# A change to a kernel

A Trainium2 kernel in Tile. Each change is traced through the code before it is run; then its result is given, and at the end why.

## The inputs

From the reference program:

~~~python
D_MODEL = 1024
BATCH = 1
SEQ = 512
DEPTH = 1
GRID_W = 64
HEAD_DIM = 64
N_Q_HEADS = 8
N_KV_HEADS = 2
GQA_GROUP = N_Q_HEADS // N_KV_HEADS
ATTN_W = N_Q_HEADS * HEAD_DIM
KV_W = N_KV_HEADS * HEAD_DIM
Q_BLOCK = 128
ROPE_THETA = 10000.0
SSD_HEAD_DIM = 64
SSD_HEADS = 8
SSD_W = SSD_HEADS * SSD_HEAD_DIM
SSD_GROUPS = 2
HEADS_PER_GROUP = SSD_HEADS // SSD_GROUPS
D_STATE = 64
D_CONV = 7
CONV_CH = SSD_W + 2 * SSD_GROUPS * D_STATE
CHUNK = 128
SPLIT_SIZES = (ATTN_W, KV_W, KV_W, SSD_W, CONV_CH, 2 * SSD_HEADS, 2 * D_MODEL)
IN_PROJ = sum(SPLIT_SIZES)
N_EXPERT_GROUPS = 4
EXPERTS_PER_GROUP = 4
N_EXPERTS = N_EXPERT_GROUPS * EXPERTS_PER_GROUP
TOP_K_IN_GROUP = 2
D_EXPERT = 512
EPS = 1e-6
kernel_name = "hybrid_gqa_ssd_hiermoe_block"
_drawn_inputs = setup_inputs
def setup_inputs(seed: int = 0) -> dict:
    key = jax.random.key(seed)
    ks = jax.random.split(key, 24)
    f32 = jnp.float32
    L = DEPTH
    def nrm(k, shape, fan_in):
        return jax.random.normal(k, shape, f32) * (fan_in ** -0.5)
    def gain(k, shape):
        return 1.0 + 0.02 * jax.random.normal(k, shape, f32)
    dt0 = jnp.exp(jax.random.uniform(ks[9], (L, 2, SSD_HEADS), f32, math.log(1e-3), math.log(1e-1)))
    dt_bias = dt0 + jnp.log(-jnp.expm1(-dt0))
    return {
        "x": jax.random.normal(ks[0], (BATCH, SEQ, D_MODEL), f32),
        "norm_mix_w": gain(ks[1], (L, D_MODEL)),
        "w_in": nrm(ks[2], (L, D_MODEL, IN_PROJ), D_MODEL),
        "b_gate": 0.02 * jax.random.normal(ks[3], (L, 2 * D_MODEL), f32),
        "q_norm_w": gain(ks[4], (L, HEAD_DIM)),
        "k_norm_w": gain(ks[5], (L, HEAD_DIM)),
        "w_attn_o": nrm(ks[6], (L, ATTN_W, D_MODEL), ATTN_W),
        "conv_w": nrm(ks[7], (L, D_CONV, CONV_CH), D_CONV),
        "conv_b": 0.02 * jax.random.normal(ks[8], (L, CONV_CH), f32),
        "dt_bias": dt_bias,
        "a_log": jnp.log(jax.random.uniform(ks[10], (L, 2, SSD_HEADS), f32, 1.0, 16.0)),
        "d_skip": 1.0 + 0.1 * jax.random.normal(ks[11], (L, SSD_HEADS), f32),
        "ssd_norm_w": gain(ks[12], (L, SSD_W)),
        "w_ssd_o": nrm(ks[13], (L, SSD_W, D_MODEL), SSD_W),
        "w_out": nrm(ks[14], (L, D_MODEL, D_MODEL), D_MODEL),
        "norm_ffn_w": gain(ks[15], (L, D_MODEL)),
        "w_router_group": nrm(ks[16], (L, D_MODEL, N_EXPERT_GROUPS), D_MODEL),
        "b_router_group": 0.01 * jax.random.normal(ks[17], (L, N_EXPERT_GROUPS), f32),
        "w_router_expert": nrm(ks[18], (L, D_MODEL, N_EXPERTS), D_MODEL),
        "b_router_expert": 0.01 * jax.random.normal(ks[19], (L, N_EXPERTS), f32),
        "w1": nrm(ks[20], (L, N_EXPERTS, D_MODEL, D_EXPERT), D_MODEL),
        "w3": nrm(ks[21], (L, N_EXPERTS, D_MODEL, D_EXPERT), D_MODEL),
        "w2": nrm(ks[22], (L, N_EXPERTS, D_EXPERT, D_MODEL), D_EXPERT),
    }
def setup_inputs(seed=0):
    import zlib
    import numpy as np
    out = dict(_drawn_inputs(seed))
    spreads = {}
    factors = {'b_gate': 4.849,
     'q_norm_w': 8.0,
     'k_norm_w': 8.0,
     'norm_ffn_w': 2.86,
     'b_router_group': 4.088,
     'b_router_expert': 8.0}
    for name, (base, spread) in spreads.items():
        noise = np.random.default_rng([zlib.crc32(name.encode()), seed]).standard_normal(out[name].shape)
        drawn = base * np.exp(spread * noise) if base else spread * noise
        out[name] = __import__('jax').numpy.asarray(drawn.astype(out[name].dtype))
    for name, factor in factors.items():
        out[name] = (out[name] * factor).astype(out[name].dtype)
    return out
~~~

## The kernel

This version passes the check below. Parts that the changes do not touch are left out, as marked.

~~~python
import math
from contextlib import ExitStack
import numpy as np
import concourse.bass as bass
import concourse.tile as tile
from concourse import mybir
from concourse._compat import with_exitstack
F32 = mybir.dt.float32
F32R = mybir.dt.float32r
BF16 = mybir.dt.bfloat16
I32 = mybir.dt.int32
AF = mybir.ActivationFunctionType
ALU = mybir.AluOpType
AX = mybir.AxisListType
PSUM = bass.MemoryType.PSUM
P = 128
S = 512
D = 1024
NT = S // P
KD = D // P
NH = 8
HD = 64
NE = 16
DE = 512
EPS = 1e-6
C_ID, C_TF, C_TB, C_TS, C_IO = 0, 128, 256, 384, 512
C_TOK = 640
C_TC = 644
C_COS = 652
C_SIN = C_COS + 256
C_N = C_SIN + 256
NB_RAW, NB_WHL = 3, 2
NA8, NA4, NA2 = 4, 8, 9
NE4, NE4B, NE4C = 16, 8, 1
NG, AHEAD = 3,2
HP = 100000
NORM_ACT = (0, 4)
SK = (2, 1, 1, 2)
SEG_ACT = 2
SSDN = 34
PSB = {"mm": 2, "sc": 3, "tp": 2, "ac": 1}
CAP, OVF = 96, 104
R_CW, R_CB, R_BG, R_SN, R_NF, R_N = 32, 74, 80, 96, 100, 108
# ... lines 44 to 66 left out
def tile_block(ctx: ExitStack, tc: tile.TileContext, x, norm_mix_w, w_in, b_gate, q_norm_w, k_norm_w,
# ... lines 68 to 71 left out
    V, A, T, G = nc.vector, nc.scalar, nc.tensor, nc.gpsimd
    x, out = x[0], out[0]
    ctx.enter_context(tc.manual_schedule(engines={nc.sync.engine}))
    cp = ctx.enter_context(tc.tile_pool(name="cp", bufs=1))
    tiny = ctx.enter_context(tc.tile_pool(name="tiny", bufs=2))
    rawp = ctx.enter_context(tc.tile_pool(name="rawp", bufs=NB_RAW))
    whl = ctx.enter_context(tc.tile_pool(name="whl", bufs=NB_WHL))
    psp = ctx.enter_context(tc.tile_pool(name="psp", bufs=2, space=PSUM))
    h2_d = tc.dram_tile([S, D], F32, name="h2_d")
    at_d = tc.dram_tile([64, P], F32, name="at_d")
    tab_d = tc.dram_tile([NE, P, 2 * NT], F32, name="tab_d")
    def bank(tag, nm):
        return psp.tile([P, 512], F32, tag=tag, name=nm, bufs=PSB[tag])
    def pool(name, side=None):
        st = ExitStack()
        p = st.enter_context(tc.tile_pool(name=name, bufs=1, side=side, reuse_waits="tile"))
        return p, st
    def alloc(pl_, tag, kb, bufs):
        def f(nm, dt=F32, pat=None, **kw):
            t_ = pl_.tile([P, kb * 256], dt, tag=tag, name=nm, bufs=bufs)
            return t_.rearrange(pat, **kw) if pat else t_
        return f
    def rsqrt(y, v, n, nm, tmp=None):
        if tmp is None:
            t = tiny.tile([P, n], I32, tag="rq_t%d" % n, name=nm + "_t")
            a = tiny.tile([P, n], F32, tag="rq_a%d" % n, name=nm + "_a")
        else:
            t, a = tmp
        V.tensor_scalar(t, v.bitcast(I32), 1, None, op0=ALU.logical_shift_right)
        V.tensor_scalar(y.bitcast(I32), t, -1, 0x5F3759DF, op0=ALU.mult, op1=ALU.add)
        for _ in range(3):
            V.tensor_tensor(a, y, y, op=ALU.mult)
            V.scalar_tensor_tensor(a, a, -0.5, v, op0=ALU.mult, op1=ALU.mult)
            V.scalar_tensor_tensor(y, a, 1.5, y, op0=ALU.add, op1=ALU.mult)
    def split(hi, lo, src):
        A.activation(hi, src, AF.Copy)
        V.tensor_tensor(lo, src, hi.bitcast(F32), op=ALU.subtract)
    wpools, wcount = [whl], [0]
    r4 = alloc(rawp, "raw", 4, NB_RAW)
    def hl_pair(nm):
        wp = wpools[wcount[0] % len(wpools)]
        wcount[0] += 1
        return [wp.tile([P, 1024], F32R, tag=x_, name=nm + "_" + x_) for x_ in ("hi", "lo")]
    def wsplit(raw, k, n, nm, after=None):
        hi, lo = [t_[:, :k * n].rearrange("p (k n) -> p k n", k=k) for t_ in hl_pair(nm)]
        if after:
            with tc.issue_after(after[0].ins):
                A.activation(hi, raw, AF.Copy)
            with tc.issue_after(after[1].ins):
                V.tensor_tensor(lo, raw, hi.bitcast(F32), op=ALU.subtract)
        else:
            with tc.high_priority(HP):
                split(hi, lo, raw)
        return hi, lo
    def piece(k, n, nm, parts):
        raw = rawp.tile([P, 1024], F32, tag="raw", name=nm + "_r")[:, :k * n].rearrange("p (k n) -> p k n", k=k)
        for (a, b, s) in parts:
            nc.sync.dma_start(raw[:, :, a:b], s)
        return wsplit(raw, k, n, nm)
    def mm3(ps, lh, ll, rh, rl, first, last):
        T.matmul(ps, lhsT=lh, rhs=rh, start=first, stop=False)
        T.matmul(ps, lhsT=lh, rhs=rl, start=False, stop=False)
        T.matmul(ps, lhsT=ll, rhs=rh, start=False, stop=last)
    gp, gp_x = pool("gp")
    g8 = alloc(gp, "g8", 8, 4)
# ... lines 137 to 141 left out
    a4 = alloc(ap1, "a4", 4, NA4)
    def a2(nm, dt=F32, pat=None, **kw):
        t_ = ap1.tile([P, 520], dt, tag="a2", name=nm, bufs=NA2)[:, 0:512]
        return t_.rearrange(pat, **kw) if pat else t_
# ... lines 146 to 150 left out
    w_in_v = w_in[0].rearrange("(k p) f -> p k f", p=P)
    xts, kvraw = [], []
    def load_x(t):
        xt = xp2[t // 2][:, t % 2, :]
        nc.sync.dma_start(xt, x[t * P:(t + 1) * P, :])
        xts.append(xt)
    KV_K = (0, 3, 6, 8)
# ... lines 158 to 160 left out
        raw = r4("kv_r%d" % k0)[:, :(k1 - k0) * 272].rearrange("p (k n) -> p k n", n=272)
# ... lines 162 to 165 left out
    cst = cp.tile([P, C_COS], F32, name="cst")
    nc.scalar.dma_start(cst, consts[:, 0:C_COS])
    ident = cst[:, C_ID:C_ID + P]
    trif = cst[:, C_TF:C_TF + P]
    trib = cst[:, C_TB:C_TB + P]
    iota = cst[:, C_IO:C_IO + P]
    identr = cp.tile([P, P], F32R, name="identr")
    ones = cp.tile([P, P], F32, name="ones")
    G.memset(ones, 1.0)
    rows = cp.tile([P, P], F32, name="rows")
    G.memset(rows, 0.0)
    pc = cp.tile([P, R_N], F32, name="pc")
    prm = cp.tile([P, 180], F32, name="prm")
# ... lines 179 to 182 left out
    wr = cp.tile([P, KD, 20], F32, name="wr")
    G.dma_start(wr[:, :, 0:4], w_router_group[0].rearrange("(k p) f -> p k f", p=P))
    G.dma_start(wr[:, :, 4:20], w_router_expert[0].rearrange("(k p) f -> p k f", p=P))
    K4 = "p (k s) -> p k s"
    hTh = [h8("hTh%d" % i, F32R, K4, k=4) for i in range(2)]
    hTl = [h8("hTl%d" % i, F32R, K4, k=4) for i in range(2)]
    qkr = [qp.tile([P, 640], F32, tag="qk", name="qk%d" % t, bufs=4) for t in range(NT)]
    v_s = qp.tile([P, NT, 2, P], F32R, tag="v_s", name="v_s")
    dtr = cp.tile([P, NT, 16], F32, name="dtr")
    kvw, qw = [], []
    def tok_weights():
        for k0, k1, raw in zip(KV_K[:-1], KV_K[1:], kvraw):
# ... lines 195 to 208 left out
        bk = bank("sc", "kv_b%d" % t)
# ... lines 210 to 217 left out
        bk = bank("mm", "q_b%d" % t)
# ... lines 219 to 223 left out
    ss1 = cp.tile([P, NT], F32, name="ss1")
    rs1 = cp.tile([P, NT], F32, name="rs1")
# ... lines 226 to 238 left out
    ssq = cp.tile([P, NT, 10], F32, name="ssq")
    rsq = cp.tile([P, NT, 10], F32, name="rsq")
# ... lines 241 to 258 left out
        V.tensor_tensor(qkr[t], qkr[t], t1, op=ALU.add)
    _, v_h = norm1(0)
    with tc.issue_after(v_h.ins):
        tok_weights()
        wsw = cp.tile([P, 2, HD], F32, name="wsw")
# ... lines 264 to 289 left out
    dsk = cp.tile([4, 2], F32, name="dsk")
# ... lines 291 to 303 left out
    rc = cp.tile([P, NT, NE, 5], BF16, name="rc")
    V.tensor_copy(rc[:, :, :, 0:2],
                  cst[:, C_TC:C_TC + 8].rearrange("p (t j) -> p t j", j=2).unsqueeze(2).to_broadcast([P, NT, NE, 2]))
    tkd = cp.tile([P, NT], F32, name="tkd")
    V.tensor_scalar(tkd, cst[:, C_TOK:C_TOK + NT], float(1 - S), None, op0=ALU.add)
    onb = cp.tile([P, P], BF16, name="onb")
    tsb = cp.tile([P, P], BF16, name="tsb")
# ... lines 311 to 313 left out
    aexp = cp.tile([P, 16], F32, name="aexp")
    with tc.issue_after(a_sq.ins):
        A.activation(aexp, prm[:, 16:32], AF.Exp)
    def proj_chan(c0, nm, evac):
        ws_ = [piece(4, 256, "%s_w%d" % (nm, kh), [(0, 256, w_in_v[:, kh * 4:kh * 4 + 4, c0:c0 + 256])])
               for kh in range(2)]
        for j in range(2):
            bk = bank("mm", "%s_b%d" % (nm, j))
            for k in range(KD):
                wh, wl = ws_[k // 4]
                mm3(bk, wh[:, k % 4, j * P:(j + 1) * P], wl[:, k % 4, j * P:(j + 1) * P],
                    hTh[k // 4][:, k % 4, :], hTl[k // 4][:, k % 4, :], k == 0, k == KD - 1)
            evac(j, bk)
    xT = a8("xT", F32, K4, k=4)
    BC = a4("BC", F32, "p (k s) -> p k s", k=2)
    def xc(m):
        return xT[:, m, :] if m < 4 else BC[:, m - 4, :]
    for b in (2, 0, 1):
        def ev(j, bk, b=b):
            m = 2 * b + j
            u_ = ap1.tile([P, 520], F32, tag="a2", name="up%d" % m, bufs=NA2)
            V.memset(u_[:, 0:3], 0.0)
            V.memset(u_[:, S + 3:S + 6], 0.0)
            A.activation(u_[:, 3:S + 3], bk, AF.Copy)
            A.activation(xc(m), u_[:, 0:S], AF.Identity,
                         scale=pc[:, R_CW + m:R_CW + m + 1], bias=pc[:, R_CB + m:R_CB + m + 1])
            for q in range(1, 7):
                i = R_CW + q * 6 + m
                V.scalar_tensor_tensor(xc(m), u_[:, q:q + S], pc[:, i:i + 1], xc(m), op0=ALU.mult, op1=ALU.add)
            A.activation(xc(m), xc(m), AF.Silu)
        proj_chan(1280 + 256 * b, "xbc%d" % b, ev)
    ksh = b4("ksh", F32R, "p (g s) -> p g s", g=2)
    ksl = b4("ksl", F32R, "p (g s) -> p g s", g=2)
    def pair_split(dst, src):
        A.activation(dst[:, :, 0, :], src, AF.Copy)
        V.tensor_tensor(dst[:, :, 1, :], src, dst[:, :, 0, :].bitcast(F32), op=ALU.subtract)
    def head_t(tiles, j, nm):
        pt = psp.tile([P, 512], F32R, tag="tp", name=nm)
        for t in range(NT):
            T.transpose(pt[:, t * P:(t + 1) * P], tiles[t][:, j, :, :].rearrange("p a d -> p (a d)"), identr)
        return pt.bitcast(F32)
    kd = []
    for t in range(NT):
        k_ = b2("kd%d" % t, F32R, "p (g j a d) -> p g j a d", g=2, j=2, a=2)
        src = qkr[t][:, 512:640].rearrange("p (g d) -> p g d", g=2)
        for a_ in range(2):
            A.activation(k_[:, :, 0, a_, :], src, AF.Copy)
        for a_ in range(2):
            V.tensor_tensor(k_[:, :, 1, a_, :], src, k_[:, :, 0, 0, :].bitcast(F32), op=ALU.subtract)
        kd.append(k_.rearrange("p g j a d -> p (g j) a d"))
    for g in range(2):
        A.activation(ksh[:, g, :], head_t(kd, 2 * g, "pkh%d" % g), AF.Copy)
        A.activation(ksl[:, g, :], head_t(kd, 2 * g + 1, "pkl%d" % g), AF.Copy)
    def t64(nm, f=NT * 16):
        return cp.tile([P, f], F32, name=nm)
    dt, da, An, wend, etot = [t64(n).rearrange("p (c d h) -> p c d h", c=NT, d=2)
                              for n in ("dt", "da", "An", "wend", "etot")]
    def fl(ap):
        return ap.rearrange("p c d h -> p (c d h)")
    dr2 = dtr.rearrange("p c d -> p (c d)")
    sf = a2("sf")
    u, r, s_, z_, pl = [sf[:, i * 64:(i + 1) * 64] for i in range(5)]
    V.scalar_tensor_tensor(u, dr2, -1.0, dr2, op0=ALU.mult, op1=ALU.min)
    A.activation(u, u, AF.Exp)
    V.tensor_scalar(r, u, 2.0, None, op0=ALU.add)
    V.reciprocal(r, r)
    V.tensor_tensor(s_, u, r, op=ALU.mult)
    V.tensor_tensor(z_, s_, s_, op=ALU.mult)
    V.tensor_scalar(pl, z_, 1.0 / 17, None, op0=ALU.mult)
    for n in (15, 13, 11, 9, 7, 5, 3):
        V.scalar_tensor_tensor(pl, pl, 1.0 / n, z_, op0=ALU.add, op1=ALU.mult)
    V.scalar_tensor_tensor(pl, pl, 1.0, s_, op0=ALU.add, op1=ALU.mult)
    V.tensor_scalar(u, dr2, 0.0, None, op0=ALU.max)
    V.scalar_tensor_tensor(fl(dt), pl, 2.0, u, op0=ALU.mult, op1=ALU.add)
    V.scalar_tensor_tensor(da.rearrange("p c d h -> p c (d h)"), dt.rearrange("p c d h -> p c (d h)"), -1.0,
                           aexp.unsqueeze(1).to_broadcast([P, NT, 16]), op0=ALU.mult, op1=ALU.mult)
    pa = bank("sc", "pa")
    T.matmul(pa[:, 0:32], lhsT=trif, rhs=da[:, :, 0, :], start=True, stop=True)
    T.matmul(pa[:, 32:64], lhsT=trib, rhs=da[:, :, 1, :], start=True, stop=True)
    T.matmul(pa[:, 64:128], lhsT=ones, rhs=fl(da), start=True, stop=True)
    for d in range(2):
        V.tensor_copy(An[:, :, d, :], pa[:, d * 32:(d + 1) * 32].rearrange("p (c h) -> p c h", h=8))
    A.activation(fl(etot), pa[:, 64:128], AF.Exp)
    V.tensor_tensor(fl(wend), pa[:, 64:128], fl(An), op=ALU.subtract)
    A.activation(wend, wend, AF.Exp)
    V.tensor_tensor(wend, wend, dt, op=ALU.mult)
    pat = bank("sc", "pat")
    T.transpose(pat[:64, :P], fl(An), ident)
    at_s = cp.tile([64, P], F32, name="at_s")
    V.tensor_copy(at_s, pat[:64, :P])
    G.dma_start(at_d, at_s)
    x_tok = a8("x_tok", F32, K4, k=4)
    B_tok = a2("B_tok", F32, "p (c n) -> p c n", c=NT)
    Cd = a4("Cd", F32, "p (g s) -> p g s", g=2)
    for g in range(2):
        for hf in range(2):
            A.activation(Cd[hf * 64:(hf + 1) * 64, g, :], BC[g * 64:(g + 1) * 64, 1, :], AF.Copy)
    pt = bank("tp", "pbt")
    for c in range(NT):
        T.transpose(pt[:, c * P:(c + 1) * P], BC[:, 0, c * P:(c + 1) * P], ident)
    A.activation(B_tok.rearrange("p c n -> p (c n)"), pt, AF.Copy)
    St = a8("St", F32, K4, k=4)
    Sa = a8("Sa", F32, K4, k=4)
    for c in range(NT):
        pt = bank("tp", "pxt%d" % c)
        for m in range(4):
            T.transpose(pt[:, m * P:(m + 1) * P], xT[:, m, c * P:(c + 1) * P], ident)
        A.activation(x_tok[:, c, :], pt, AF.Copy)
        xw = a4("xw%d" % c, F32, "p (d h q) -> p d h q", d=2, h=8)
        for d in range(2):
            V.tensor_tensor(xw[:, d], x_tok[:, c, :].rearrange("p (h q) -> p h q", q=64),
                            wend[:, c, d, :].unsqueeze(2).to_broadcast([P, 8, 64]), op=ALU.mult)
        for g in range(2):
            st = bank("sc", "st%d_%d" % (c, g))
            for d in range(2):
                T.matmul(st[d * 64:(d + 1) * 64, :256], lhsT=B_tok[:, c, g * 64:(g + 1) * 64],
                         rhs=xw[:, d, g * 4:g * 4 + 4, :].rearrange("p h q -> p (h q)"), start=True, stop=True)
            A.activation(St[:, c, g * 256:(g + 1) * 256], st[:, :256], AF.Copy)
    V.memset(Sa[0:64, 0, :], 0.0)
    V.memset(Sa[64:128, 3, :], 0.0)
    for lo_, cur, nxt in ((0, 0, 1), (64, 3, 2), (0, 1, 2), (64, 2, 1), (0, 2, 3), (64, 1, 0)):
        sl = slice(lo_, lo_ + 64)
        d = lo_ // 64
        if (d == 0 and cur == 0) or (d == 1 and cur == 3):
            V.tensor_copy(Sa[sl, nxt, :], St[sl, cur, :])
        else:
            V.tensor_tensor(Sa[sl, nxt, :].rearrange("p (h q) -> p h q", q=64),
                            Sa[sl, cur, :].rearrange("p (h q) -> p h q", q=64),
                            etot[sl, cur, d, :].unsqueeze(2).to_broadcast([64, 8, 64]), op=ALU.mult)
            V.tensor_tensor(Sa[sl, nxt, :], Sa[sl, nxt, :], St[sl, cur, :], op=ALU.add)
    yT = g8("yT", F32, K4, k=4)
    for c in range(NT):
        py = bank("ac", "py%d" % c)
        for g in range(2):
            un = "%d_%d" % (c, g)
            gs_ = slice(g * 64, (g + 1) * 64)
            cs = slice(c * P, (c + 1) * P)
            Ab = a4("Ab" + un, F32, "p (d h i) -> p d h i", d=2, h=4)
            for d in range(2):
                r0 = c * 16 + d * 8 + g * 4
                G.dma_start(Ab[:, d].rearrange("p h i -> p (h i)"),
                            at_d[r0:r0 + 4, :].rearrange("r i -> (r i)").partition_broadcast(P))
            pcb = bank("sc", "pcb" + un)
            T.matmul(pcb[:, :P], lhsT=BC[gs_, 0, cs], rhs=BC[gs_, 1, cs], start=True, stop=True)
            cbm = tiny.tile([P, 2, P], F32, tag="cbm", name="cbm" + un)
            V.tensor_tensor(cbm[:, 0, :], pcb[:, :P], trif, op=ALU.mult)
            V.tensor_tensor(cbm[:, 1, :], pcb[:, :P], trib, op=ALU.mult)
            seg = a4("seg" + un, F32, "p (d h i) -> p d h i", d=2, h=4)
            for d in range(2):
                for hh in range(4):
                    an = An[:, c, d, g * 4 + hh:g * 4 + hh + 1]
                    if d < SEG_ACT:
                        A.activation(seg[:, d, hh, :], Ab[:, d, hh, :], AF.Relu, bias=an, scale=-1.0)
                    else:
                        V.tensor_scalar(seg[:, d, hh, :], Ab[:, d, hh, :], an, 0.0, op0=ALU.subtract, op1=ALU.min)
                if SEG_ACT == 1:
                    A.activation(seg[:, d], seg[:, d], AF.Exp, scale=(-1.0 if d < SEG_ACT else 1.0))
            if SEG_ACT != 1:
                A.activation(seg, seg, AF.Exp, scale=(-1.0 if SEG_ACT else 1.0))
            for d in range(2):
                for hh in range(4):
                    V.scalar_tensor_tensor(seg[:, d, hh, :], seg[:, d, hh, :],
                                           dt[:, c, d, g * 4 + hh:g * 4 + hh + 1], cbm[:, d, :],
                                           op0=ALU.mult, op1=ALU.mult)
            M = a2("M" + un, F32, "p (h i) -> p h i", h=4)
            V.tensor_tensor(M, seg[:, 0], seg[:, 1], op=ALU.add)
            E2 = a2("E2" + un, F32, "p (h i) -> p h i", h=4)
            A.activation(E2[0:64], Ab[0:64, 0], AF.Exp)
            A.activation(E2[64:128], Ab[64:128, 1], AF.Exp)
            V.tensor_tensor(E2, E2, Cd[:, g, cs].unsqueeze(1).to_broadcast([P, 4, P]), op=ALU.mult)
            for hh in range(4):
                h = g * 4 + hh
                o = py[(h % 2) * 64:(h % 2) * 64 + 64, (h // 2) * P:(h // 2 + 1) * P]
                T.matmul(o, lhsT=x_tok[:, c, h * 64:(h + 1) * 64], rhs=M[:, hh, :], start=True, stop=False)
                T.matmul(o, lhsT=Sa[:, c, h * 64:(h + 1) * 64], rhs=E2[:, hh, :], start=False, stop=True)
        for m in range(4):
            V.scalar_tensor_tensor(yT[:, m, cs], xT[:, m, cs], pc[:, m:m + 1], py[:, m * P:(m + 1) * P],
                                   op0=ALU.mult, op1=ALU.add)
    zs = g8("zs", F32, K4, k=4)
    for b in range(2):
        def ev_z(j, bk, b=b):
            A.activation(zs[:, 2 * b + j, :], bk, AF.Copy)
        proj_chan(768 + 256 * b, "z%d" % b, ev_z)
    attT_h = a8("attT_h", F32R, K4, k=4)
    attT_l = a8("attT_l", F32R, K4, k=4)
    ar, qss, qd = None, {}, None
    def q_heads(h):
        nonlocal qd
        if h % 4 == 0:
            qd = []
            for i in range(2):
                q2_ = b4("qd%d_%d" % (h, i), F32R, "p (t h a d) -> p t h a d", t=2, h=4, a=2)
                for t in range(2):
                    pair_split(q2_[:, t], qkr[2 * i + t][:, h * HD:(h + 4) * HD].rearrange("p (h d) -> p h d", d=HD))
                    qd.append(q2_[:, t])
        qss[h] = b2("qs%d" % h, F32R)
        A.activation(qss[h], head_t(qd, h % 4, "pqt%d" % h), AF.Copy)
    prs, pts, pos, ars = {}, {}, {}, {}
    def scores(u):
        h, qt = divmod(u, NT)
        kv, un = h // 4, "%d_%d" % (h, qt)
        sc = bank("sc", "sc" + un)
        ql = qss[h][:, qt * P:(qt + 1) * P]
        T.matmul(sc, lhsT=ql, rhs=ksh[:, kv, :], start=True, stop=False)
        T.matmul(sc, lhsT=ql, rhs=ksl[:, kv, :], start=False, stop=True)
        nm = tiny.tile([P, 1], F32, tag="nm", name="nm" + un, bufs=4)
        V.tensor_reduce(nm, sc, axis=AX.X, op=ALU.max, negate=True)
        pr_ = b2("pr" + un)
        sm = tiny.tile([P, 1], F32, tag="sm", name="sm" + un, bufs=4)
        A.activation(pr_, sc, AF.Exp, bias=nm, accum_out=sm)
# ... lines 524 to 529 left out
    def probs_t(u):
        h, qt = divmod(u, NT)
        if qt % 2 == 0:
            pts[u // 2] = [b4("PT%s%d" % (x_, u // 2), F32R, "p (k q) -> p k q", k=NT) for x_ in "hl"]
        PTh, PTl = pts[u // 2]
        pr_ = prs.pop(u)
        pt = bank("tp", "ppt%d" % u)
        for kt in range(NT):
            T.transpose(pt[:, kt * P:(kt + 1) * P], pr_[:, kt * P:(kt + 1) * P], ident)
        q2 = slice((qt % 2) * P, (qt % 2 + 1) * P)
        split(PTh[:, :, q2], PTl[:, :, q2], pt.rearrange("p (k q) -> p k q", k=NT))
    def values(j):
        h, qh = divmod(j, 2)
        if qh == 0:
            pos[h] = bank("ac", "po%d" % h)
        PTh, PTl = pts.pop(j)
        o = pos[h][:, qh * 256:(qh + 1) * 256]
        for kt in range(NT):
            T.matmul(o, lhsT=v_s[:, kt, h // 4, :], rhs=PTh[:, kt, :], start=(kt == 0), stop=False)
            T.matmul(o, lhsT=v_s[:, kt, h // 4, :], rhs=PTl[:, kt, :], start=False, stop=(kt == NT - 1))
    def head_out(h):
        hb = (h % 2) * 64
        if h % 2 == 0:
            ars[0] = b2("ar%d" % h)
        ar = ars[0]
        tm = b2("tm%d" % h)[0:64, :]
        po = pos.pop(h)
        A.activation(tm, po[64:128, :], AF.Copy)
        V.tensor_tensor(ar[hb:hb + 64, :], po[0:64, :], tm, op=ALU.add)
        if h % 2 == 1:
            split(attT_h[:, h // 2, :], attT_l[:, h // 2, :], ar)
    ssd_parts = {}
    def ssd_norm(_):
        A.activation(zs, zs, AF.Silu)
        V.tensor_tensor(yT, yT, zs, op=ALU.mult)
# ... lines 565 to 570 left out
        vy = cp.tile([P, NT], F32, name="vy")
        ry = cp.tile([P, NT], F32, name="ry")
# ... lines 573 to 578 left out
        ssdT_h = a8("ssdT_h", F32R, K4, k=4)
        ssdT_l = a8("ssdT_l", F32R, K4, k=4)
# ... lines 581 to 588 left out
    for u in range(NH * NT):
        steps.setdefault(u, []).append((3, scores, u))
        steps.setdefault(u + SK[0], []).append((2, probs_t, u))
    for h in range(NH):
        steps.setdefault(h * NT - SK[3], []).append((4, q_heads, h))
        for qh in range(2):
            steps.setdefault(h * NT + 2 * qh + 1 + SK[0] + SK[1], []).append((1, values, 2 * h + qh))
        steps.setdefault(h * NT + 3 + SK[0] + SK[1] + SK[2], []).append((0, head_out, h))
    steps.setdefault(SSDN, []).append((5, ssd_norm, 0))
    for i in sorted(steps):
        for _, f, a in sorted(steps[i], key=lambda r_: r_[0]):
            f(a)
    ssdT_h, ssdT_l = ssd_parts["h"], ssd_parts["l"]
    gat = [g8("gat%d" % i, F32, K4, k=4) for i in range(4)]
    for b in range(8):
        def ev_g(j, bk, b=b):
            m = 2 * b + j
            A.activation(gat[m // 4][:, m % 4, :], bk, AF.Identity, bias=pc[:, R_BG + m:R_BG + m + 1])
        proj_chan(2064 + 256 * b, "g%d" % b, ev_g)
    for i in range(4):
        A.activation(gat[i], gat[i], AF.Sigmoid)
    hp_x.close()
    mp, mp_x = pool("mp", "right")
    m8 = alloc(mp, "m8", 8, 4)
    mTh = [m8("mTh%d" % i, F32R, K4, k=4) for i in range(2)]
    mTl = [m8("mTl%d" % i, F32R, K4, k=4) for i in range(2)]
    wa_v = w_attn_o[0].rearrange("(k p) f -> p k f", p=P)
    wo_v = w_ssd_o[0].rearrange("(k p) f -> p k f", p=P)
    for b in range(4):
        wah, wal = piece(4, 256, "wa%d" % b, [(0, 256, wa_v[:, :, b * 256:(b + 1) * 256])])
        wsh, wsl = piece(4, 256, "wo%d" % b, [(0, 256, wo_v[:, :, b * 256:(b + 1) * 256])])
        for j in range(2):
            m = 2 * b + j
            js = slice(j * P, (j + 1) * P)
            pA = bank("mm", "pA%d" % m)
            for k in range(4):
                mm3(pA, wah[:, k, js], wal[:, k, js], attT_h[:, k, :], attT_l[:, k, :], k == 0, k == 3)
            pS = bank("mm", "pS%d" % m)
            for k in range(4):
                mm3(pS, wsh[:, k, js], wsl[:, k, js], ssdT_h[:, k, :], ssdT_l[:, k, :], k == 0, k == 3)
            ga, gs = gat[m // 4][:, m % 4, :], gat[2 + m // 4][:, m % 4, :]
            V.tensor_tensor(ga, ga, pA, op=ALU.mult)
            V.tensor_tensor(gs, gs, pS, op=ALU.mult)
            V.tensor_tensor(ga, ga, gs, op=ALU.add)
            split(mTh[m // 4][:, m % 4, :], mTl[m // 4][:, m % 4, :], ga)
    ap1_x.close()
    qp_x.close()
    gp_x.close()
    ep = ctx.enter_context(tc.tile_pool(name="ep", bufs=1, reuse_waits="tile"))
    e4 = alloc(ep, "e4", 4, NE4)
    whl2 = ctx.enter_context(tc.tile_pool(name="whl2", bufs=2, reuse_waits="tile"))
# ... lines 640 to 643 left out
    wr_h = cp.tile([P, KD, 20], F32R, name="wr_h")
    wr_l = cp.tile([P, KD, 20], F32R, name="wr_l")
    V.tensor_tensor(wr, wr, pc[:, R_NF:R_NF + KD].unsqueeze(2).to_broadcast([P, KD, 20]), op=ALU.mult)
    split(wr_h, wr_l, wr)
    mk = cp.tile([P, NT, NE], BF16, name="mk")
    cw = cp.tile([P, NT, NE], F32, name="cw")
    x2h = [lp.tile([P, 2, D], F32, tag="x2", name="x2_%d" % i, bufs=2) for i in range(2)]
# ... lines 651 to 656 left out
    def wout_piece(nh, kq):
        return piece(2, 512, "wt%d_%d" % (nh, kq), [(0, 512, wv[:, kq * 2:kq * 2 + 2, nh * 512:(nh + 1) * 512])])
    def wout_mm(bk, t, kq, w):
        for k in range(2):
            kk = kq * 2 + k
            ts_ = slice(t * P, (t + 1) * P)
            mm3(bk, mTh[kk // 4][:, kk % 4, ts_], mTl[kk // 4][:, kk % 4, ts_], w[0][:, k, :], w[1][:, k, :],
                kk == 0, kk == KD - 1)
    def x2_add(t, nh, bk):
        ns = slice(nh * 512, (nh + 1) * 512)
        xs = x2h[t // 2][:, t % 2, ns]
        V.tensor_tensor(xs, xs, bk, op=ALU.add)
        sqj = lp.tile([P, 512], F32, tag="sqj", name="sqj%d_%d" % (t, nh))
        A.activation(sqj, xs, AF.Square, accum_out=ssh[:, t, nh:nh + 1])
# ... lines 671 to 677 left out
        split(uh, ul, pt.rearrange(K4, k=4))
# ... lines 679 to 684 left out
    def logits_t(t):
        lgT = lp.tile([20, P], F32, tag="lgT", name="lgT%d" % t)
        V.tensor_copy(lgT, lgb[t][:20, :P])
        T.transpose(plt_[:, t * 20:(t + 1) * 20], lgT, ident[:20, :20])
    plt_ = bank("ac", "plt")
    ssh = cp.tile([P, NT, 2], F32, name="ssh")
    ss2 = cp.tile([P, NT], F32, name="ss2")
    rs2 = cp.tile([P, NT], F32, name="rs2")
    def h2_out(t0, t1):
        tp_ = slice(t0, t1)
        V.reduce_sum(ss2[:, tp_], ssh[:, tp_, :], axis=AX.X)
        V.tensor_scalar(ss2[:, tp_], ss2[:, tp_], 1.0 / D, EPS, op0=ALU.mult, op1=ALU.add)
        rsqrt(rs2[:, tp_], ss2[:, tp_], t1 - t0, "rs2_%d" % t0)
        for t in range(t0, t1):
            V.scalar_tensor_tensor(us[t], x2h[t // 2][:, t % 2, :], rs2[:, t:t + 1], nfw, op0=ALU.mult, op1=ALU.mult)
            G.dma_start(h2_d[t * P:(t + 1) * P, :], us[t])
    def rt(nm, shape, dt_=F32):
        return lp.tile([P] + shape, dt_, tag="r_" + nm, name="r_" + nm)
    lg = rt("lg", [NT, 20])
    def lg_t(t):
        V.scalar_tensor_tensor(lg[:, t, :], plt_[:, t * 20:(t + 1) * 20], rs2[:, t:t + 1], prm[:, 160:180],
                               op0=ALU.mult, op1=ALU.add)
# ... lines 707 to 717 left out
        bk = bank("mm", "px1_%d" % t)
# ... lines 719 to 734 left out
    def b4_(a):
        return a.unsqueeze(2).to_broadcast([P, n5, 4])
# ... lines 737 to 742 left out
    V.reduce_max(mx5, lv, axis=AX.X)
    V.tensor_tensor(pr, lv, b4_(mx5), op=ALU.subtract)
    a_exp = A.activation(pr, pr, AF.Exp)
    V.reduce_sum(sm5, pr, axis=AX.X)
    V.reciprocal(sm5, sm5)
    V.tensor_tensor(pr, pr, b4_(sm5), op=ALU.mult)
# ... lines 749 to 752 left out
    V.reduce_sum(wn, beat, axis=AX.X)
# ... lines 754 to 766 left out
        T.matmul(o, lhsT=tsb, rhs=mk[:, t, :], start=(t == 0), stop=True)
    slot = cp.tile([P, NT, NE], F32, name="slot")
    V.scalar_tensor_tensor(slot, mk, -1.0, tkd.unsqueeze(2).to_broadcast([P, NT, NE]), op0=ALU.add, op1=ALU.mult)
    V.tensor_tensor(slot, slot, pp[:, 0:NT * NE].rearrange("p (t e) -> p t e", t=NT), op=ALU.add)
    oh0 = lp.tile([P, NT, CAP], F32, tag="oh0", name="oh0")
# ... lines 772 to 787 left out
    V.reduce_sum(wsum, cw, axis=AX.X)
    V.reciprocal(wsum, wsum)
    V.tensor_tensor(cw, cw, wsum.unsqueeze(2).to_broadcast([P, NT, NE]), op=ALU.mult)
    V.tensor_tensor(cw, cw, gv.unsqueeze(2).to_broadcast([P, NT, NE]), op=ALU.mult)
# ... lines 792 to 799 left out
    cnt = cp.tile([P, NE], F32, name="cnt")
# ... lines 801 to 806 left out
    def hilo(tag, bufs, k, nm, n):
        t_ = xp.tile([P, k, OVF], F32R, tag=tag, name=nm, bufs=bufs)
        return t_[:, :, :n]
    def slots(sl, rhs_cols, nm, n):
        pi = bank("tp", "pi" + nm)
        oh = xp.tile([P, NT, OVF], BF16, tag="oh", name="oh" + nm, bufs=2)
# ... lines 813 to 817 left out
        ix = tiny.tile([P, 1], I32, tag="ix", name="ix" + nm, bufs=6)
        V.tensor_scalar(ix[:n], pi[:n, 0:1], pi[:n, 1:2], None, op0=ALU.add)
        ti = tiny.tile([P, 1], F32, tag="ti", name="ti" + nm, bufs=6)
        V.reduce_sum(ti[:n], pi[:n, 2:5], axis=AX.X)
        return ix, ti[:n]
    def stage0(sl, rhs_cols, nm, n=CAP):
        with tc.high_priority(2 * HP):
            ix, c = slots(sl, rhs_cols, nm, n)
        if nm == "e0":
            return ix, c, None
        g = gb("g" + nm)
        G.indirect_dma_start(g[:n], None, h2_d, bass.IndirectOffsetOnAxis(ap=ix[:n, 0:1], axis=0))
        return ix, c, g
# ... lines 831 to 834 left out
    def epiece(src, k, n, nm, after=None):
        raw = raws[ecount[0]](nm + "_r", F32, "p (k n) -> p k n", k=k)
        ecount[0] += 1
        nc.sync.dma_start(raw, src)
        return wsplit(raw, k, n, nm, after)
    def tokens_in(st, nm, n=CAP):
        ix, c, g = st
        hh_ = hilo("hh", 4, KD, "hh" + nm, n)
        hl_ = hilo("hh", 4, KD, "hl" + nm, n)
        with tc.high_priority(2 * HP):
            for kb in range(2):
                pt = bank("tp", "pg%s_%d" % (nm, kb))
                for j in range(4):
                    T.transpose(pt[:, j * P:j * P + n], g[:n, (kb * 4 + j) * P:(kb * 4 + j + 1) * P], ident[:n, :n])
                split(hh_[:, kb * 4:kb * 4 + 4, :], hl_[:, kb * 4:kb * 4 + 4, :],
                      pt.rearrange("p (k s) -> p k s", k=4)[:, :, :n])
        return ix, c, hh_, hl_
    def up(st, w, nm, n=CAP, after=None):
        ix, c, hh_, hl_ = st
        p_ = bank("mm", "p" + nm)
        for q in range(4):
            wh, wl = epiece(w[:, q * 2:q * 2 + 2, :], 2, 512, "%s_%d" % (nm, q), after)
            for k in range(2):
                kk = q * 2 + k
                mm3(p_[:n], hh_[:, kk, :], hl_[:, kk, :], wh[:, k, :], wl[:, k, :], kk == 0, kk == KD - 1)
        return p_
    def gate(st, pu, pv, nm, n=CAP):
        sl = b2("sl" + nm)
        with tc.high_priority(2 * HP):
            A.activation(sl[:n], pu[:n], AF.Silu)
            V.tensor_tensor(sl[:n], sl[:n], pv[:n], op=ALU.mult)
        return st[0], st[1], sl
    def gated(st, nm, n=CAP):
        ix, c, sl = st
        gh = hilo("gh", 4, 4, "gh" + nm, n)
        gl = hilo("gh", 4, 4, "gl" + nm, n)
        with tc.high_priority(2 * HP):
            pt = bank("tp", "pq" + nm)
            for j in range(4):
                T.transpose(pt[:, j * P:j * P + n], sl[:n, j * P:(j + 1) * P], ident[:n, :n])
            split(gh, gl, pt.rearrange("p (k s) -> p k s", k=4)[:, :, :n])
        return ix, c, gh, gl
    def down(st, w2s, nm, n=CAP):
        ix, c, gh, gl = st
        py = [bank("sc", "y%d%s" % (nb, nm)) for nb in range(2)]
# ... lines 880 to 887 left out
        G.indirect_dma_start(out, bass.IndirectOffsetOnAxis(ap=ix[:n, 0:1], axis=0), y[:n], None,
                             compute_op=ALU.add)
# ... lines 890 to 892 left out
    def do0(e):
        return stage0(slot[:, :, e], lambda t: rc[:, t, e, :], "e%d" % e)
# ... lines 895 to 911 left out
    nxi = cp.tile([P, NE + 1], I32, name="nxi")
    nxf = cp.tile([P, NE + 1], F32, name="nxf")
# ... lines 914 to 918 left out
    tab = cp.tile([P, NE, 2 * NT], F32, name="tab")
# ... lines 920 to 922 left out
    cur = cp.tile([P, 2 * NT], F32, name="cur")
    rcx = cp.tile([P, NT, 5], BF16, name="rcx")
    dfx = cp.tile([P, NT], F32, name="dfx")
# ... lines 926 to 948 left out
_INS = ["x", "norm_mix_w", "w_in", "b_gate", "q_norm_w", "k_norm_w", "w_attn_o", "conv_w", "conv_b",
        "dt_bias", "a_log", "d_skip", "ssd_norm_w", "w_ssd_o", "w_out", "norm_ffn_w",
        "w_router_group", "b_router_group", "w_router_expert", "b_router_expert", "w1", "w3", "w2"]
def kernel(**inputs):
# ... lines 953 to 958 left out
    for name, a in vals.items():
        arrays["in_%s_dram" % name] = a
        args.append(nc.dram_tensor("in_%s_dram" % name, a.shape, mybir.dt.from_np(a.dtype), kind="ExternalInput").ap())
    args.append(nc.dram_tensor("out_0_dram", (1, S, D), F32, kind="ExternalOutput").ap())
# ... lines 963 to 967 left out
~~~

## The check

Each version is built for the chip and then run in the instruction-level simulator with its race detector on. The run must end, and the outputs must be finite and agree with the reference within bounds. A version can fail by a data race, a semaphore race, a deadlock, NaN or inf, wrong values, a read of memory that it has not written, or a refusal by the build. The simulator fills memory that was never written with NaN and refuses most reads of bytes that still belong to an earlier tile. Tile gives a tile its slot at its first write; tiles of one tag take their slots in the order in which the code first writes them, while other ready work may be reordered; a deadlock over slots is found when the kernel is built.

## Change 1, to the kernel above

~~~diff
--- before.py
+++ after.py
@@ -36,8 +36,13 @@
 HP = 100000
 NORM_ACT = (0, 4)
 SK = (2, 1, 1, 2)
-SEG_ACT = 2
-SSDN = 34
+SSDN = 4
+F_A = 8
+F_B = 8
+F_B2 = 2
+F_C = 4
+F_D = 4
+F_E = 1.5
 PSB = {"mm": 2, "sc": 3, "tp": 2, "ac": 1}
 CAP, OVF = 96, 104
 R_CW, R_CB, R_BG, R_SN, R_NF, R_N = 32, 74, 80, 96, 100, 108
@@ -71,7 +76,7 @@
     nc = tc.nc
     V, A, T, G = nc.vector, nc.scalar, nc.tensor, nc.gpsimd
     x, out = x[0], out[0]
-    ctx.enter_context(tc.manual_schedule(engines={nc.sync.engine}))
+    ctx.enter_context(tc.manual_schedule(engines={nc.sync.engine, T.engine}))
     cp = ctx.enter_context(tc.tile_pool(name="cp", bufs=1))
     tiny = ctx.enter_context(tc.tile_pool(name="tiny", bufs=2))
     rawp = ctx.enter_context(tc.tile_pool(name="rawp", bufs=NB_RAW))
@@ -315,15 +320,35 @@
     with tc.issue_after(a_sq.ins):
         A.activation(aexp, prm[:, 16:32], AF.Exp)
     def proj_chan(c0, nm, evac):
-        ws_ = [piece(4, 256, "%s_w%d" % (nm, kh), [(0, 256, w_in_v[:, kh * 4:kh * 4 + 4, c0:c0 + 256])])
-               for kh in range(2)]
         for j in range(2):
+            wh, wl = piece(KD, P, "%s_w%d" % (nm, j), [(0, P, w_in_v[:, :, c0 + j * P:c0 + (j + 1) * P])])
             bk = bank("mm", "%s_b%d" % (nm, j))
             for k in range(KD):
-                wh, wl = ws_[k // 4]
-                mm3(bk, wh[:, k % 4, j * P:(j + 1) * P], wl[:, k % 4, j * P:(j + 1) * P],
-                    hTh[k // 4][:, k % 4, :], hTl[k // 4][:, k % 4, :], k == 0, k == KD - 1)
-            evac(j, bk)
+                mm3(bk, wh[:, k, :], wl[:, k, :], hTh[k // 4][:, k % 4, :], hTl[k // 4][:, k % 4, :],
+                    k == 0, k == KD - 1)
+                if k == KD - 1:
+                    evac(j, bk)
+                yield
+    def filler():
+        for b in range(2):
+            def ev_z(j, bk, b=b):
+                A.activation(zs[:, 2 * b + j, :], bk, AF.Copy)
+            yield from proj_chan(768 + 256 * b, "z%d" % b, ev_z)
+        for b in range(8):
+            def ev_g(j, bk, b=b):
+                m = 2 * b + j
+                if m % 4 == 0:
+                    gat.append(g8("gat%d" % (m // 4), F32, K4, k=4))
+                A.activation(gat[m // 4][:, m % 4, :], bk, AF.Identity, bias=pc[:, R_BG + m:R_BG + m + 1])
+            yield from proj_chan(2064 + 256 * b, "g%d" % b, ev_g)
+        yield
+    gat, fstate = [], [0.0, filler()]
+    def fill(n):
+        fstate[0] += n
+        while fstate[0] >= 1:
+            fstate[0] -= 1
+            if next(fstate[1], 1) == 1:
+                break
     xT = a8("xT", F32, K4, k=4)
     BC = a4("BC", F32, "p (k s) -> p k s", k=2)
     def xc(m):
@@ -341,7 +366,9 @@
                 i = R_CW + q * 6 + m
                 V.scalar_tensor_tensor(xc(m), u_[:, q:q + S], pc[:, i:i + 1], xc(m), op0=ALU.mult, op1=ALU.add)
             A.activation(xc(m), xc(m), AF.Silu)
-        proj_chan(1280 + 256 * b, "xbc%d" % b, ev)
+        for _ in proj_chan(1280 + 256 * b, "xbc%d" % b, ev):
+            pass
+    zs = g8("zs", F32, K4, k=4)
     ksh = b4("ksh", F32R, "p (g s) -> p g s", g=2)
     ksl = b4("ksl", F32R, "p (g s) -> p g s", g=2)
     def pair_split(dst, src):
@@ -364,6 +391,7 @@
     for g in range(2):
         A.activation(ksh[:, g, :], head_t(kd, 2 * g, "pkh%d" % g), AF.Copy)
         A.activation(ksl[:, g, :], head_t(kd, 2 * g + 1, "pkl%d" % g), AF.Copy)
+    fill(F_A)
     def t64(nm, f=NT * 16):
         return cp.tile([P, f], F32, name=nm)
     dt, da, An, wend, etot = [t64(n).rearrange("p (c d h) -> p c d h", c=NT, d=2)
@@ -387,6 +415,7 @@
     V.scalar_tensor_tensor(fl(dt), pl, 2.0, u, op0=ALU.mult, op1=ALU.add)
     V.scalar_tensor_tensor(da.rearrange("p c d h -> p c (d h)"), dt.rearrange("p c d h -> p c (d h)"), -1.0,
                            aexp.unsqueeze(1).to_broadcast([P, NT, 16]), op0=ALU.mult, op1=ALU.mult)
+    fill(F_B)
     pa = bank("sc", "pa")
     T.matmul(pa[:, 0:32], lhsT=trif, rhs=da[:, :, 0, :], start=True, stop=True)
     T.matmul(pa[:, 32:64], lhsT=trib, rhs=da[:, :, 1, :], start=True, stop=True)
@@ -397,6 +426,7 @@
     V.tensor_tensor(fl(wend), pa[:, 64:128], fl(An), op=ALU.subtract)
     A.activation(wend, wend, AF.Exp)
     V.tensor_tensor(wend, wend, dt, op=ALU.mult)
+    fill(F_B2)
     pat = bank("sc", "pat")
     T.transpose(pat[:64, :P], fl(An), ident)
     at_s = cp.tile([64, P], F32, name="at_s")
@@ -414,7 +444,8 @@
     A.activation(B_tok.rearrange("p c n -> p (c n)"), pt, AF.Copy)
     St = a8("St", F32, K4, k=4)
     Sa = a8("Sa", F32, K4, k=4)
-    for c in range(NT):
+    xws = {}
+    def state_in(c):
         pt = bank("tp", "pxt%d" % c)
         for m in range(4):
             T.transpose(pt[:, m * P:(m + 1) * P], xT[:, m, c * P:(c + 1) * P], ident)
@@ -423,12 +454,21 @@
         for d in range(2):
             V.tensor_tensor(xw[:, d], x_tok[:, c, :].rearrange("p (h q) -> p h q", q=64),
                             wend[:, c, d, :].unsqueeze(2).to_broadcast([P, 8, 64]), op=ALU.mult)
+        xws[c] = xw
+    def state(c):
+        xw = xws.pop(c)
         for g in range(2):
             st = bank("sc", "st%d_%d" % (c, g))
             for d in range(2):
                 T.matmul(st[d * 64:(d + 1) * 64, :256], lhsT=B_tok[:, c, g * 64:(g + 1) * 64],
                          rhs=xw[:, d, g * 4:g * 4 + 4, :].rearrange("p h q -> p (h q)"), start=True, stop=True)
             A.activation(St[:, c, g * 256:(g + 1) * 256], st[:, :256], AF.Copy)
+    for c in range(NT + 1):
+        if c < NT:
+            state_in(c)
+        fill(F_C)
+        if c > 0:
+            state(c - 1)
     V.memset(Sa[0:64, 0, :], 0.0)
     V.memset(Sa[64:128, 3, :], 0.0)
     for lo_, cur, nxt in ((0, 0, 1), (64, 3, 2), (0, 1, 2), (64, 2, 1), (0, 2, 3), (64, 1, 0)):
@@ -442,58 +482,62 @@
                             etot[sl, cur, d, :].unsqueeze(2).to_broadcast([64, 8, 64]), op=ALU.mult)
             V.tensor_tensor(Sa[sl, nxt, :], Sa[sl, nxt, :], St[sl, cur, :], op=ALU.add)
     yT = g8("yT", F32, K4, k=4)
-    for c in range(NT):
-        py = bank("ac", "py%d" % c)
-        for g in range(2):
-            un = "%d_%d" % (c, g)
-            gs_ = slice(g * 64, (g + 1) * 64)
+    ssd, pys = {}, {}
+    def ssd_in(u):
+        c, g = divmod(u, 2)
+        un = "%d_%d" % (c, g)
+        gs_ = slice(g * 64, (g + 1) * 64)
+        cs = slice(c * P, (c + 1) * P)
+        Ab = a4("Ab" + un, F32, "p (d h i) -> p d h i", d=2, h=4)
+        for d in range(2):
+            r0 = c * 16 + d * 8 + g * 4
+            G.dma_start(Ab[:, d].rearrange("p h i -> p (h i)"),
+                        at_d[r0:r0 + 4, :].rearrange("r i -> (r i)").partition_broadcast(P))
+        pcb = bank("sc", "pcb" + un)
+        T.matmul(pcb[:, :P], lhsT=BC[gs_, 0, cs], rhs=BC[gs_, 1, cs], start=True, stop=True)
+        cbm = tiny.tile([P, 2, P], F32, tag="cbm", name="cbm" + un)
+        V.tensor_tensor(cbm[:, 0, :], pcb[:, :P], trif, op=ALU.mult)
+        V.tensor_tensor(cbm[:, 1, :], pcb[:, :P], trib, op=ALU.mult)
+        seg = a4("seg" + un, F32, "p (d h i) -> p d h i", d=2, h=4)
+        for d in range(2):
+            for hh in range(4):
+                A.activation(seg[:, d, hh, :], Ab[:, d, hh, :], AF.Relu,
+                             bias=An[:, c, d, g * 4 + hh:g * 4 + hh + 1], scale=-1.0)
+        A.activation(seg, seg, AF.Exp, scale=-1.0)
+        for d in range(2):
+            for hh in range(4):
+                V.scalar_tensor_tensor(seg[:, d, hh, :], seg[:, d, hh, :],
+                                       dt[:, c, d, g * 4 + hh:g * 4 + hh + 1], cbm[:, d, :],
+                                       op0=ALU.mult, op1=ALU.mult)
+        M = a2("M" + un, F32, "p (h i) -> p h i", h=4)
+        V.tensor_tensor(M, seg[:, 0], seg[:, 1], op=ALU.add)
+        E2 = a2("E2" + un, F32, "p (h i) -> p h i", h=4)
+        A.activation(E2[0:64], Ab[0:64, 0], AF.Exp)
+        A.activation(E2[64:128], Ab[64:128, 1], AF.Exp)
+        V.tensor_tensor(E2, E2, Cd[:, g, cs].unsqueeze(1).to_broadcast([P, 4, P]), op=ALU.mult)
+        ssd[u] = M, E2
+    def ssd_out(u):
+        c, g = divmod(u, 2)
+        if g == 0:
+            pys[c] = bank("ac", "py%d" % c)
+        py = pys[c]
+        M, E2 = ssd.pop(u)
+        for hh in range(4):
+            h = g * 4 + hh
+            o = py[(h % 2) * 64:(h % 2) * 64 + 64, (h // 2) * P:(h // 2 + 1) * P]
+            T.matmul(o, lhsT=x_tok[:, c, h * 64:(h + 1) * 64], rhs=M[:, hh, :], start=True, stop=False)
+            T.matmul(o, lhsT=Sa[:, c, h * 64:(h + 1) * 64], rhs=E2[:, hh, :], start=False, stop=True)
+        if g == 1:
             cs = slice(c * P, (c + 1) * P)
-            Ab = a4("Ab" + un, F32, "p (d h i) -> p d h i", d=2, h=4)
-            for d in range(2):
-                r0 = c * 16 + d * 8 + g * 4
-                G.dma_start(Ab[:, d].rearrange("p h i -> p (h i)"),
-                            at_d[r0:r0 + 4, :].rearrange("r i -> (r i)").partition_broadcast(P))
-            pcb = bank("sc", "pcb" + un)
-            T.matmul(pcb[:, :P], lhsT=BC[gs_, 0, cs], rhs=BC[gs_, 1, cs], start=True, stop=True)
-            cbm = tiny.tile([P, 2, P], F32, tag="cbm", name="cbm" + un)
-            V.tensor_tensor(cbm[:, 0, :], pcb[:, :P], trif, op=ALU.mult)
-            V.tensor_tensor(cbm[:, 1, :], pcb[:, :P], trib, op=ALU.mult)
-            seg = a4("seg" + un, F32, "p (d h i) -> p d h i", d=2, h=4)
-            for d in range(2):
-                for hh in range(4):
-                    an = An[:, c, d, g * 4 + hh:g * 4 + hh + 1]
-                    if d < SEG_ACT:
-                        A.activation(seg[:, d, hh, :], Ab[:, d, hh, :], AF.Relu, bias=an, scale=-1.0)
-                    else:
-                        V.tensor_scalar(seg[:, d, hh, :], Ab[:, d, hh, :], an, 0.0, op0=ALU.subtract, op1=ALU.min)
-                if SEG_ACT == 1:
-                    A.activation(seg[:, d], seg[:, d], AF.Exp, scale=(-1.0 if d < SEG_ACT else 1.0))
-            if SEG_ACT != 1:
-                A.activation(seg, seg, AF.Exp, scale=(-1.0 if SEG_ACT else 1.0))
-            for d in range(2):
-                for hh in range(4):
-                    V.scalar_tensor_tensor(seg[:, d, hh, :], seg[:, d, hh, :],
-                                           dt[:, c, d, g * 4 + hh:g * 4 + hh + 1], cbm[:, d, :],
-                                           op0=ALU.mult, op1=ALU.mult)
-            M = a2("M" + un, F32, "p (h i) -> p h i", h=4)
-            V.tensor_tensor(M, seg[:, 0], seg[:, 1], op=ALU.add)
-            E2 = a2("E2" + un, F32, "p (h i) -> p h i", h=4)
-            A.activation(E2[0:64], Ab[0:64, 0], AF.Exp)
-            A.activation(E2[64:128], Ab[64:128, 1], AF.Exp)
-            V.tensor_tensor(E2, E2, Cd[:, g, cs].unsqueeze(1).to_broadcast([P, 4, P]), op=ALU.mult)
-            for hh in range(4):
-                h = g * 4 + hh
-                o = py[(h % 2) * 64:(h % 2) * 64 + 64, (h // 2) * P:(h // 2 + 1) * P]
-                T.matmul(o, lhsT=x_tok[:, c, h * 64:(h + 1) * 64], rhs=M[:, hh, :], start=True, stop=False)
-                T.matmul(o, lhsT=Sa[:, c, h * 64:(h + 1) * 64], rhs=E2[:, hh, :], start=False, stop=True)
-        for m in range(4):
-            V.scalar_tensor_tensor(yT[:, m, cs], xT[:, m, cs], pc[:, m:m + 1], py[:, m * P:(m + 1) * P],
-                                   op0=ALU.mult, op1=ALU.add)
-    zs = g8("zs", F32, K4, k=4)
-    for b in range(2):
-        def ev_z(j, bk, b=b):
-            A.activation(zs[:, 2 * b + j, :], bk, AF.Copy)
-        proj_chan(768 + 256 * b, "z%d" % b, ev_z)
+            for m in range(4):
+                V.scalar_tensor_tensor(yT[:, m, cs], xT[:, m, cs], pc[:, m:m + 1], py[:, m * P:(m + 1) * P],
+                                       op0=ALU.mult, op1=ALU.add)
+    for u in range(2 * NT + 1):
+        if u < 2 * NT:
+            ssd_in(u)
+        fill(F_D)
+        if u > 0:
+            ssd_out(u - 1)
     attT_h = a8("attT_h", F32R, K4, k=4)
     attT_l = a8("attT_l", F32R, K4, k=4)
     ar, qss, qd = None, {}, None
@@ -598,13 +642,9 @@
     for i in sorted(steps):
         for _, f, a in sorted(steps[i], key=lambda r_: r_[0]):
             f(a)
+        fill(F_E)
     ssdT_h, ssdT_l = ssd_parts["h"], ssd_parts["l"]
-    gat = [g8("gat%d" % i, F32, K4, k=4) for i in range(4)]
-    for b in range(8):
-        def ev_g(j, bk, b=b):
-            m = 2 * b + j
-            A.activation(gat[m // 4][:, m % 4, :], bk, AF.Identity, bias=pc[:, R_BG + m:R_BG + m + 1])
-        proj_chan(2064 + 256 * b, "g%d" % b, ev_g)
+    fill(1000)
     for i in range(4):
         A.activation(gat[i], gat[i], AF.Sigmoid)
     hp_x.close()
@@ -615,17 +655,18 @@
     wa_v = w_attn_o[0].rearrange("(k p) f -> p k f", p=P)
     wo_v = w_ssd_o[0].rearrange("(k p) f -> p k f", p=P)
     for b in range(4):
-        wah, wal = piece(4, 256, "wa%d" % b, [(0, 256, wa_v[:, :, b * 256:(b + 1) * 256])])
-        wsh, wsl = piece(4, 256, "wo%d" % b, [(0, 256, wo_v[:, :, b * 256:(b + 1) * 256])])
         for j in range(2):
             m = 2 * b + j
-            js = slice(j * P, (j + 1) * P)
+            raw = r4("wm_r%d" % m, F32, "p (k n) -> p k n", k=KD)
+            nc.sync.dma_start(raw[:, 0:4, :], wa_v[:, :, m * P:(m + 1) * P])
+            nc.sync.dma_start(raw[:, 4:8, :], wo_v[:, :, m * P:(m + 1) * P])
+            wh, wl = wsplit(raw, KD, P, "wm%d" % m)
             pA = bank("mm", "pA%d" % m)
             for k in range(4):
-                mm3(pA, wah[:, k, js], wal[:, k, js], attT_h[:, k, :], attT_l[:, k, :], k == 0, k == 3)
+                mm3(pA, wh[:, k, :], wl[:, k, :], attT_h[:, k, :], attT_l[:, k, :], k == 0, k == 3)
             pS = bank("mm", "pS%d" % m)
             for k in range(4):
-                mm3(pS, wsh[:, k, js], wsl[:, k, js], ssdT_h[:, k, :], ssdT_l[:, k, :], k == 0, k == 3)
+                mm3(pS, wh[:, 4 + k, :], wl[:, 4 + k, :], ssdT_h[:, k, :], ssdT_l[:, k, :], k == 0, k == 3)
             ga, gs = gat[m // 4][:, m % 4, :], gat[2 + m // 4][:, m % 4, :]
             V.tensor_tensor(ga, ga, pA, op=ALU.mult)
             V.tensor_tensor(gs, gs, pS, op=ALU.mult)
~~~

### Trace

1. The hunks in the diff's order.
   - Constants: `SEG_ACT` goes, `SSDN` becomes 4, and `F_A`..`F_E` are added.
   - `manual_schedule` gains `T.engine`.
   - `proj_chan` becomes a generator, with one [128, 8, 128] weight piece per `j`. `filler`, `fstate` and `fill` are new, and `gat` moves up as an empty list. Tags touched are `raw`, `hi`, `lo`, `mm` and `g8`.
   - The xbc calls drain the generator. `zs` (`g8`) is named earlier.
   - `fill(F_A)`, `fill(F_B)` and `fill(F_B2)` go in around `pa` and `pat`.
   - The state loop splits into `state_in`/`state` (tags `tp`, `a4`, `sc`), skewed by one.
   - The SSD loop splits into `ssd_in`/`ssd_out` (tags `a4`, `a2`, `cbm`, `sc`, `ac`), skewed by one.
   - Attention steps each end in `fill(F_E)`. The gate block becomes `fill(1000)`.
   - The `wa`/`wo` pieces merge into `wm`, eight channels of 128 columns.

2. Names. `filler` closes over `zs`, `gat`, `g8` and `pc`. The generator body runs only at `next`, and `zs = g8("zs", ...)` stands before `fill(F_A)`. `gat, fstate = [], [0.0, filler()]` is bound before any `fill`. `xws`, `ssd` and `pys` are bound before use. `SEG_ACT` has no printed use left. `next(fstate[1], 1) == 1` is false for the yielded `None` and true only on exhaustion, so `fill(1000)` runs to the end and breaks.

3. Does the generator cover the same sums? For `j`, the piece reads `w_in_v[:, :, c0 + j * P:c0 + (j + 1) * P]`, shape [128, 8, 128], into a `raw` view with k=8 and n=128: 1024 columns exactly. `wh[:, k, :]` is the [128, 128] stationary block for K tile k, and the moving block is `hTh[k // 4][:, k % 4, :]`. Start holds at k=0 and stop at k=7. `evac` runs inside the call that issues k=7, before the yield, so the evacuation follows all 24 matmuls. The values match the former form.

4. Call counts. Each channel block takes 8 calls: z is 2·2·8 = 32 and the gates 8·2·8 = 128, so 160 useful calls. Fills reach 8, 16 and 18; then 5·4 gives 38 after the state loop; then 9·4 gives 74 after the SSD loop. Attention step keys run from -2 (`q_heads(0)`) to 35 (`head_out(7)` at 28+3+2+1+1). That is 38 keys, 57 calls, total 131. `fill(1000)` issues the rest. No gate channel is missing before the `Sigmoid` loop.

5. Slots of `g8`, four buffers. First writes now run: `zs` at call 8; `gat0` at call 40 (the u=0 fill, 38 to 42); `yT` in `ssd_out(1)`, after call 50; `gat1` at call 72 (the u=8 fill). `gat2` comes fifth, at call 104. Does it wait on something issued later? Call 104 is 30 past 74, so the 20th attention step, i=17. `ssd_norm` stands at step 4 and holds the printed reads `A.activation(zs, zs, AF.Silu)` and `V.tensor_tensor(yT, yT, zs, ...)`. So both slots come free from earlier code, and `gat3` at call 136 takes the other. Closed, as far as the printed `g8` users go.

6. Is `zs` complete when `ssd_norm` reads it? Its last evacuation is call 32, inside the state loop; step 4 begins after 74+9 = 83 calls. `yT` is complete after `ssd_out(7)`. Reads follow writes, and Tile derives the semaphores.

7. Moving `SSDN` reorders `a8`: `ssdT_h`/`ssdT_l` are now first written before `attT_h`/`attT_l`, whose first write is `head_out(1)` at step 11. `xT`, `x_tok` and `Sa` had their last reads in the SSD loop, `St` in the recurrence before it. The earlier point has fewer live `a8` tiles than step 34 had, since `attT` is not yet live. This change eases that tag.

8. PE is now in code order. Can a PE instruction wait on a slot whose release needs a later PE instruction? Tag by tag:
   - `mm`, two banks: the filler holds at most one open bank, left mid-sum between fills; the next is opened after the previous `evac` was issued.
   - `ac`, one bank: `py0` opens in `ssd_out(0)` and is drained by VectorE in `ssd_out(1)`; `py1` opens in `ssd_out(2)`. `po` for h opens at step 4h+4, `head_out(h)` is at 4h+7, and the next opens at 4h+8.
   - `sc`, three banks: `pcb` is drained by `cbm`, `st` by the `St` copy, `sc` by `Exp`, none needing later PE work on the printed lines.
   - `tp`: each transpose bank is drained by ScalarE or VectorE straight afterwards.

   No cycle on these lines.

9. `ssd_norm` at step 4 runs with `po0` open in `ac` (`values(0)` at step 4, `values(1)` at step 6) and one filler `mm` bank open, since 83 mod 8 = 3. Its banks lie in the left-out lines, so whether it asks for `ac` or for two `mm` banks at once cannot be seen. The same applies to PE order in the left-out `u_half`, `slots` and `down` lines.

10. `a4`, eight buffers: `BC` and `Cd` stay live. With the skew, `state_in(c)` precedes `state(c-1)`, so two `xw` are live: with `ksh` and `ksl`, whose `b4` is the same tag, six in all. In the SSD loop `Ab` and `seg` both end inside `ssd_in`. `a2`, nine buffers: `M` and `E2` of two units make four, and `B_tok` is finished by `state(3)`. `cbm` ends inside `ssd_in` with two buffers. All fit.

11. `py` accumulation: each head's pair is start then stop on one region, adjacent in PE order, and `fill` comes before `ssd_out`, never inside it. Filler matmuls write other banks. The Trainium skill's PSUM page says `first_mm` clears bits over the whole bank and the quadrants written; the next head's start can clear bits only after the previous pair has finished, and data stay. An `mm` sum interrupted by other PE work keeps its bits, because two live tiles do not share a bank.

12. Segment math: with `SEG_ACT = 2` the old path was Relu with scale -1 and bias `an`, then `Exp` with scale -1. The new path is identical. The recurrence reads `St` after the state loop has called `state(3)` at c=4; each `xws.pop(c)` finds its entry. `ssd.pop(u)` finds the entry written one trip earlier.

13. Merge step: `raw = r4("wm_r%d")` is [128, 8, 128]; DMAs fill 0:4 from `wa_v` and 4:8 from `wo_v`, each [128, 4, 128]. `wsplit(raw, KD, P, ...)` reads all eight, so every byte is written first. `pA` uses 0..3 and `pS` 4..7, matching `attT` and `ssdT`. Two `mm` banks are open in sequence, and the previous pair's readers are already issued.

14. Weight slots: three `raw` and two `hi`/`lo` pairs per pool. The sync queue and PE consume pieces in the same code order; the split of piece n+2 waits on the matmuls of piece n, which precede it. `hp_x.close()` follows `fill(1000)`, so `hTh` and `hTl` are not read after their pool closes.

15. Weighing: values, shapes, slots and bank lifetimes agree on every printed line. The riskiest new access is `gat2` taking a `g8` slot amid attention, closed by `ssd_norm` at step 4 against call 104 at step 17. The residual risk is a slot cycle under in-order PE in left-out lines, chiefly `ssd_norm` beside the open `po0`. The forecast is a pass, with deadlock as the likeliest failure.

Verdict before the run: it passes the check (chance of passing: 75 in 100).

### Result

The version passed the check.

## Why change 1 passed

A near version deadlocked:

~~~text
DeadlockException: Deadlock detected!
Tile gat2_2319 (needed by I-2320, InstActivation from kernel.py::337) is waiting for a slot of tag 'g8' of pool 'gp' (bufs=4); all of that tag's slots are held by gat0_1281, gat1_1706, yT_1242, zs_908.
Tile g5_b0_2509 (needed by I-2510, InstMatmult from kernel.py::132) is waiting for a slot of tag 'mm' of pool 'psp' (bufs=2); all of that tag's slots are held by g4_b0_2194, g4_b1_2349.
Tile g6_w0_hi_2828 (needed by I-2830, InstActivation from kernel.py::107) is waiting for a slot of tag 'hi' of pool 'whl' (bufs=2); all of that tag's slots are held by g5_w0_hi_2505, g5_w1_hi_2682.
[cut]
~~~

From that version to this one:

~~~diff
--- before.py
+++ after.py
@@ -37,6 +37,11 @@
 NORM_ACT = (0, 4)
 SK = (2, 1, 1, 2)
-SSDN = 34
-F_A, F_B, F_B2, F_C, F_D, F_E = 8, 8, 2, 4, 4, 1.5
+SSDN = 4
+F_A = 8
+F_B = 8
+F_B2 = 2
+F_C = 4
+F_D = 4
+F_E = 1.5
 PSB = {"mm": 2, "sc": 3, "tp": 2, "ac": 1}
 CAP, OVF = 96, 104
~~~

The weak place is the `g8` tag: `gp` has four slots and the new order first-writes `zs`, `gat0`, `yT`, `gat1`, then `gat2`. `gat2` therefore needs `zs` or `yT` released by work that does not stand behind its waiting write. `SSDN = 4` puts `ssd_norm`, with `A.activation(zs, zs, AF.Silu)` and `V.tensor_tensor(yT, yT, zs, op=ALU.mult)`, at step 4. `gat2` is first written at call 104, in step 18.

The near version has `SSDN = 34`; the fill constants are equal in value. Its message names this wait: `gat2_2319` waits while all four slots are held by `gat0_1281`, `gat1_1706`, `yT_1242` and `zs_908`. The undrained banks `g4_b0_2194` and `g4_b1_2349` then hold both `mm` slots, so `g5_b0_2509` stalls. That is call 113, in step 24, still before step 34. Because `manual_schedule` now holds `T.engine` to code order, later PE work stands behind that matmul. That `ssd_norm` or something before it needs such work is likely: its lines are partly left out and the message is cut.

The deciding rule, from the stated check and the message: a tile's slot must come free through work that does not stand behind the waiting write.

On a chip. No chip run of this version is shown, and a pass in the simulator leaves that open.

The trace in hindsight. The forecast was right; step 5 decided it. Steps 4, 5, 6, 9 and 15 miscount, because no step has key -1.
- Step 4: "38 keys, 57 calls, total 131". The keys are -2 and 0 to 35: 37 keys, 55 calls, total 129.
- Step 5: "the 20th attention step, i=17". The 20th key is 18.
- Step 6: "74+9 = 83 calls". Five steps precede step 4, so 7 calls: 81.
- Step 9: "83 mod 8 = 3". 81 mod 8 = 1, though a bank is still open.
- Step 15: "step 17". It is 18.

None changes the order 4 before 18. The pass settles for the simulator the doubt in steps 9 and 15 about left-out `ssd_norm`, `u_half`, `slots` and `down`; `g8` users outside the printed lines rested unseen in step 5.

To carry over. When work is interleaved as filler and an engine is fixed to code order, list each tag's first writes in the new order and check that whatever frees the slot for the tile beyond the buffer count is issued before it.
